# A change to a kernel

A Trainium2 kernel in Tile. Each change is traced through the code before it is run; then its result is given, and at the end why.

## The inputs

From the reference program:

~~~python
D_MODEL = 1024
BATCH = 1
SEQ = 256
DEPTH = 2
MIX_WIDTH = D_MODEL
LRU_WIDTH = MIX_WIDTH // 2
LRU_BLOCKS = 8
LRU_BLOCK_DIM = LRU_WIDTH // LRU_BLOCKS
CONV_WIDTH = 4
LRU_C = 8.0
N_HEADS = 8
HEAD_DIM = (MIX_WIDTH - LRU_WIDTH) // N_HEADS
N_KV = 2
Q_PER_KV = N_HEADS // N_KV
NSA_WIDTH = N_HEADS * HEAD_DIM
KV_WIDTH = N_KV * HEAD_DIM
N_BRANCHES = 3
CMP_BLOCK = 32
CMP_STRIDE = 16
SEL_BLOCK = 64
SEL_TOPN = 16
WINDOW = 512
Q_BLOCK = 128
FORCE_BONUS = 1e4
NEG = -1e30
PEER_HEADS = 8
PEER_KEYS = 128
PEER_TOPK = 16
PEER_KEY_DIM = 128
N_EXPERTS = PEER_KEYS * PEER_KEYS
PEER_CHUNK = 512
IN_SPLITS = (LRU_WIDTH, LRU_WIDTH, NSA_WIDTH, KV_WIDTH, KV_WIDTH, KV_WIDTH, KV_WIDTH, KV_WIDTH, KV_WIDTH, N_HEADS * N_BRANCHES)
IN_COLS = sum(IN_SPLITS)
ALPHA = (2 * DEPTH) ** 0.25
BETA = (8 * DEPTH) ** -0.25
LN_EPS = 1e-5
kernel_name = 'hybrid_rglru_nsa_peer_deepnorm'
~~~

The reference program's inputs, by name, type and shape:

~~~text
x: float32 [1, 256, 1024]
w_in: float32 [2, 1024, 2328]
b_in: float32 [2, 2328]
conv_w: float32 [2, 4, 512]
conv_b: float32 [2, 512]
lru_wa: float32 [2, 8, 64, 64]
lru_ba: float32 [2, 512]
lru_wx: float32 [2, 8, 64, 64]
lru_bx: float32 [2, 512]
lru_lambda: float32 [2, 512]
cmp_pos_k: float32 [2, 32, 64]
cmpk_w1: float32 [2, 2048, 64]
cmpk_b1: float32 [2, 64]
cmpk_w2: float32 [2, 64, 64]
cmpk_b2: float32 [2, 64]
cmp_pos_v: float32 [2, 32, 64]
cmpv_w1: float32 [2, 2048, 64]
cmpv_b1: float32 [2, 64]
cmpv_w2: float32 [2, 64, 64]
cmpv_b2: float32 [2, 64]
gn_lru_g: float32 [2, 512]
gn_nsa_g: float32 [2, 512]
w_out: float32 [2, 1024, 1024]
ln1_g: float32 [2, 1024]
ln1_b: float32 [2, 1024]
peer_wq: float32 [2, 1024, 2048]
peer_subkeys: float32 [2, 2, 128, 128]
peer_u: float32 [2, 16384, 1024]
peer_v: float32 [2, 16384, 1024]
ln2_g: float32 [2, 1024]
ln2_b: float32 [2, 1024]
~~~

## The kernel

This version passes the check below. Parts that the changes do not touch are left out, as marked.

~~~python
import itertools
import math
from contextlib import ExitStack
import numpy as np
import concourse.bass as bass
import concourse.tile as tile
from concourse import mybir
from concourse._compat import with_exitstack
F32 = mybir.dt.float32
F32R = mybir.dt.float32r
BF = mybir.dt.bfloat16
F16 = mybir.dt.float16
U32 = mybir.dt.uint32
AF = mybir.ActivationFunctionType
ALU = mybir.AluOpType
AX = mybir.AxisListType
D = 1024
S = 256
NL = 2
NCH = D // 128
ALPHA = (2 * NL) ** 0.25
EPS = 1e-5
GSC = 32768.0
ORDER = ("d2 I0 c0 d4 I1 g2 d1 V3 c1 V1 V2 P V0 G3 G0 d0 G1 g0 b0 b1 g1 d3 T h0 d5 G2 q2 h1 q1 g3 kv D S q0 q3 "
# ... lines 25 to 33 left out
LOADS = ["o%d" % i for i in range(8)] + ["f%d" % i for i in range(4)] + ["w0", "w1"]
ORDER2 = ("a0 a1 a2 a3 a4 a7 m0 b0 b1 b2 X0 X1 b3 b4 b7 p0 m1 p1 Y0 Y1 p2 p3 X2 r0 X3 r1 r2 r3 p4 p5 f0 f1 Y2 Y3 "
          "p6 p7 R0 r4 r5 f2 R1 r6 r7 A1 A0")
FIRST = ("i0", "i1", "i8")
EV_DVE = ({"I12", "X01", "g3", "t10", "t3", "t5", "v0"},
          {"I10", "I11", "L0", "L2", "X01", "Y11", "c0", "c1", "g0", "k1", "q2", "q3", "t11", "t2", "t4", "t6", "t7", "v1"})
NVH = 3
NHF = 2
ROOT_ACT = {1, 2, 3}
NACT = 8
NU0 = 11
NSP = 17
NPOOL = 14
NCAND = 50
CNT = [16 // (i + 1) for i in range(16)]
OFF = [sum(CNT[:i]) for i in range(16)]
PV = {}
# ... lines 51 to 56 left out
NPV = _n
CC = {}
# ... lines 59 to 63 left out
NCC = _n
NC0 = CC["av"].stop
@with_exitstack
def trunk_kernel(ctx: ExitStack, tc: tile.TileContext, x, xt, cst, lam, pvec, brow, w_in, w_lx, w_v, w_q4, lru_w,
                 cmp_w1, cmp_w2, w_out, lnrow, wq, sk, u_tab, v_tab, out):
    nc = tc.nc
    PE, DVE, ACT, POOL = nc.tensor, nc.vector, nc.scalar, nc.gpsimd
    TB = (slice(0, 128), slice(128, 256))
    ALL = slice(0, 256)
    HALF = (slice(0, 256), slice(256, 512))
    NTBS = (8, 6)
    cpool = ctx.enter_context(tc.tile_pool(name="cpool", bufs=1))
    ring = ctx.enter_context(tc.tile_pool(name="ring", bufs=3))
    state = ctx.enter_context(tc.tile_pool(name="state", bufs=1))
    psp = ctx.enter_context(tc.tile_pool(name="psp", bufs=8, space=bass.MemoryType.PSUM))
    def bank():
        return psp.tile([128, 512], F32, tag="ps", name="ps")
    def wtile(src, shape, lo_eng, dst=None):
        n = int(np.prod(shape))
        raw = ring.tile([128, 1024], F32, tag="raw", name="raw", bufs=4)
        if dst is None:
            dst = (ring.tile([128, 1024], F32R, tag="hi", name="hi"), ring.tile([128, 1024], F32R, tag="lo", name="lo"))
        nc.sync.dma_start(raw[:, :n], src)
        hi, lo, raw = dst[0][:, :n], dst[1][:, :n], raw[:, :n]
        ACT.copy(hi, raw)
        lo_eng.tensor_tensor(lo, raw, hi, op=ALU.subtract)
        if len(shape) == 2:
            hi = hi.rearrange("p (a b) -> p a b", a=shape[0])
            lo = lo.rearrange("p (a b) -> p a b", a=shape[0])
        return hi, lo
    def mm3(ps, a, b, start, stop, order=((0, 0), (0, 1), (1, 0))):
        for i, (m, n) in enumerate(order):
            PE.matmul(ps, a[m], b[n], start=start and i == 0, stop=stop and i == 2)
    def col_mm(ps, w, xT):
        for c in range(NCH):
            mm3(ps, (w[0][:, c], w[1][:, c]), (xT[:, c, 0], xT[:, c, 1]), c == 0, c == NCH - 1)
    def col_mm2(ps, w, xT):
        for c in range(NCH):
            PE.matmul(ps, w[0][:, c], xT[:, c], start=c == 0, stop=False, skip_group_check=True)
            PE.matmul(ps[:, :S], w[1][:, c], xT[:, c, 0], start=False, stop=c == NCH - 1, skip_group_check=True)
    def row_mm(ps, w, xTf, tb, c, start, stop):
        PE.matmul(ps, xTf[:, c, TB[tb]], w, start=start, stop=stop)
    def row_trans(ps):
        row = ring.tile([128, 512], F32, tag="raw", name="row", bufs=4)
        ACT.copy(row, ps)
        pt = bank()
        for j in range(4):
            PE.transpose(pt[:, j * 128:j * 128 + 128], row[:, j * 128:j * 128 + 128], ident)
        return pt.rearrange("p (j t) -> p j t", t=128)
    def rtile(src, shape):
        raw = ring.tile([128, 1024], F32, tag="raw", name="raw", bufs=4)
        raw = raw[:, :shape[0] * shape[1]].rearrange("p (a b) -> p a b", a=shape[0])
        nc.sync.dma_start(raw, src)
        return raw
    def raw_mm(ps, raw):
        for c in range(NCH):
            PE.matmul(ps, raw[:, c], xTf[:, c], start=c == 0, stop=c == NCH - 1)
    def new_xT():
        return state.tile([128, NCH, 2, S], F32R, name="xT")
    def new_xTf():
        return state.tile([128, NCH, S], F32, tag="xTf", name="xTf")
    def rsqrt(dst, v, tmp, var=None):
        u = tmp[0].bitcast(U32)
        DVE.tensor_scalar(u, v.bitcast(U32), 1, None, op0=ALU.logical_shift_right)
        DVE.tensor_scalar(dst.bitcast(U32), u, -1.0, float(0x5f3759df), op0=ALU.mult, op1=ALU.add)
        DVE.tensor_scalar(tmp[0], v, -0.5, None, op0=ALU.mult)
        for _ in range(3):
            DVE.tensor_tensor(tmp[1], dst, dst, op=ALU.mult)
            DVE.tensor_tensor(tmp[1], tmp[1], tmp[0], op=ALU.mult)
            DVE.scalar_tensor_tensor(dst, tmp[1], 1.5, dst, op0=ALU.add, op1=ALU.mult)
    def rsqrt_act(dst, v, tmp, var):
        ACT.activation(tmp[1], var, AF.Sqrt, bias=eps)
        DVE.tensor_scalar(tmp[0], v, -0.5, None, op0=ALU.mult)
        DVE.reciprocal(dst, tmp[1])
        DVE.tensor_tensor(tmp[1], dst, dst, op=ALU.mult)
        DVE.tensor_tensor(tmp[1], tmp[1], tmp[0], op=ALU.mult)
        DVE.scalar_tensor_tensor(dst, tmp[1], 1.5, dst, op0=ALU.add, op1=ALU.mult)
    def ln_stats(pool, z, tb):
        st = pool.tile([128, 2, 6], F32, name="bnst", bufs=2)
        mv = pool.tile([128, 6], F32, name="bnmv", bufs=2)
        for i in range(2):
            DVE.bn_stats(st[:, i], z[:, tb, i * 512:(i + 1) * 512])
        DVE.bn_aggr(mv[:, 0:2], st)
        DVE.tensor_scalar(mv[:, 2:3], mv[:, 1:2], EPS, None, op0=ALU.add)
        return mv
    def ln_rows(pool, z, tb, root):
        mv = ln_stats(pool, z, tb)
        root(mv[:, 3:4], mv[:, 2:3], (mv[:, 4:5], mv[:, 5:6]), mv[:, 1:2])
        for i in range(2):
            c = slice(i * 512, i * 512 + 512)
            DVE.tensor_scalar(xres[:, tb, c], z[:, tb, c], mv[:, 0:1], mv[:, 3:4], op0=ALU.subtract, op1=ALU.mult)
    ROOTS = [rsqrt_act if i in ROOT_ACT else rsqrt for i in range(4)]
    def ln_trans(pv, gname, bname, tb, q, key):
        ps = bank()
# ... lines 158 to 168 left out
    def x_split(xT, s, t):
        ACT.copy(xT[:, s, 0, t], xTf[:, s, t])
        DVE.tensor_tensor(xT[:, s, 1, t], xTf[:, s, t], xT[:, s, 0, t], op=ALU.subtract)
    def ln_gb(new, row):
        gb = [[new(), new()] for _ in range(2)]
        for hf in range(2):
            for i in range(2):
                nc.sync.dma_start(gb[hf][i], lnrow[row[0], row[1] + i, hf * 512:hf * 512 + 512].unsqueeze(0)
                                  .to_broadcast([128, 512]))
        return gb
    def ln_affine(gb, tb):
        for hf in range(2):
            xx = xres[:, tb, hf * 512:hf * 512 + 512]
            DVE.tensor_tensor(xx, xx, gb[hf][0], op=ALU.mult)
            DVE.tensor_tensor(xx, xx, gb[hf][1], op=ALU.add)
    xres = state.tile([128, 2, D], F32, name="xres")
# ... lines 185 to 196 left out
    C = cpool.tile([128, NC0], F32, name="cst_sb")
    ident = C[:, CC["ident"]]
    eps = cpool.tile([128, 1], F32, name="eps")
    POOL.memset(eps, EPS)
    identb = cpool.tile([128, 128], BF, name="identb")
    iota = cpool.tile([128, 128, 2], F16, name="iota")
    i16 = cpool.tile([128, 2, 16], F16, name="i16")
    spt = cpool.tile([128, NL * 4, 7], F32, name="spt")
# ... lines 205 to 208 left out
        DVE.tensor_scalar(num, wexp, 2.0, None, op0=ALU.add)
        DVE.reciprocal(num, num)
        DVE.tensor_tensor(num, num, wexp, op=ALU.mult)
        DVE.tensor_tensor(sq, num, num, op=ALU.mult)
# ... lines 213 to 216 left out
        DVE.tensor_tensor(acc_, acc_, num, op=ALU.mult)
        DVE.tensor_scalar(sq, lm, -1.0, 0.0, op0=ALU.mult, op1=ALU.max)
        DVE.scalar_tensor_tensor(acc_, acc_, 2.0, sq, op0=ALU.mult, op1=ALU.add)
        DVE.tensor_scalar(sp8, acc_, 8.0, None, op0=ALU.mult)
    spill = ctx.enter_context(tc.tile_pool(name="spill", bufs=1, space=bass.MemoryType.DRAM))
    pw = {}
    nc.sync.dma_start(C, cst[:, :NC0])
    for l in range(NL):
        pv = state.tile([128, NPV], F32, name="pvec_sb", bufs=2)
        nc.sync.dma_start(pv, pvec[l])
        with tc.tile_pool(name="mix", bufs=1, reuse_waits="tile") as mp, \
             tc.tile_pool(name="mixc", bufs=1, reuse_waits="tile") as mpc:
            M = mpc.tile([128, NCC - NC0], F32, name="cmix")
            cw1 = [mpc.tile([128, 16, 64], F32, name="cw1" + i) for i in "ab"]
            cw2 = mpc.tile([64, 192], F32, name="cw2")
            brw = mpc.tile([1, 344], F32, name="brw")
            lw = mpc.tile([128, 2, 4, 128], F32, name="lw")
            onerow = mpc.tile([1, 128], F32, name="onerow")
            POOL.memset(onerow, 1.0)
            def pcol(name, j=0):
                k = PV[name].start + j
                return pv[:, k:k + 1]
            def mc(name):
                return M[:, CC[name].start - NC0:CC[name].stop - NC0]
            def affine(k, dst, src, scale=1.0, bias=0.0):
                if k in EV_DVE[l]:
                    if isinstance(scale, float) and scale == 1.0 and isinstance(bias, float):
                        DVE.tensor_copy(dst, src)
                    elif isinstance(bias, float):
                        DVE.tensor_scalar(dst, src, scale, None, op0=ALU.mult)
                    else:
                        DVE.tensor_scalar(dst, src, scale, bias, op0=ALU.mult, op1=ALU.add)
                elif isinstance(bias, float):
                    ACT.activation(dst, src, AF.Copy, scale=scale)
                else:
                    ACT.activation(dst, src, AF.Identity, bias=bias, scale=scale)
            W = dict(pw)
            def load(k):
                kind, i = k[0], int(k[1:])
                if kind == "i":
                    W[k] = wtile(w_in[l, i], (8, 128), DVE)
                elif kind == "o":
                    nc.sync.dma_start(ow[:, i], w_out[l, i])
                    W[k] = ow[:, i]
                elif kind == "w":
                    W[k] = rtile(wq[l, i], (8, 128))
                else:
                    W[k] = (mpc if QT[i] == "xc" else mp).tile([128, 2, 512], F32, tag=QT[i], name="qf")
                    nc.sync.dma_start(W[k], w_q4[l, :, 2 * i:2 * i + 2])
            def weights(k):
                if k not in W:
                    load(k)
                return W[k]
            def proj(i, evac):
                w = weights("i%d" % i)
                ps = bank()
                col_mm(ps[:, :256], w, xT)
                evac(ps[:, :256])
            bs = mp.tile([128, 10], F32, name="bs")
            b8, bh, kvh = bs[:, 0:4], bs[:, 4:8], bs[:, 8:10]
            kcr = mp.tile([128, 2, 256], F32, name="kcr")
            qT = mp.tile([128, 4, 256], F32, name="qT")
            kT = mp.tile([128, 2, 256], F32, name="kT")
            vrow = mp.tile([128, 2, 280], F32, name="vrow")
            def proj_v_end():
                for tb in range(2):
                    PE.matmul(psv[tb][:, :280], onerow, brw[:, :280], start=False, stop=True)
                    g = vrow[:, tb, 256:280]
                    affine("v%d" % tb, vrow[:, tb, :256], psv[tb][:, :256])
                    ACT.activation(g, psv[tb][:, 256:280], AF.Sigmoid)
            xpad = mpc.tile([128, 4, 260], F32, name="xpad")
            POOL.memset(xpad[:, :, 0:4], 0.0)
            gl = mp.tile([128, 4, 256], F32, name="gl")
            xc = mpc.tile([128, 4, 256], F32, name="xc")
            rr = mp.tile([128, 4, 256], F32, name="rr")
            ii = mp.tile([128, 4, 256], F32, name="ii")
            aa = mp.tile([128, 4, 256], F32, name="aa")
            th = mp.tile([128, 4, 256], F32, name="th")
            sl = mp.tile([128, 8], F32, name="sl")
            yT = mp.tile([128, 8, 256], F32, name="yT")
            ow = mp.tile([128, 8, 1024], F32, name="ow")
            def lru_in(tb):
                for j in range(4) if l else (2 * tb, 2 * tb + 1):
                    src, t0 = (lxT[tb][:, j], 128 * tb) if l else (lx[j][:, :256], 0)
                    affine("I%d%d" % (tb, j), xpad[:, j, 4 + t0:4 + t0 + src.shape[-1]], src, bias=pcol("b", 8 + j))
            def lru_conv(j):
                DVE.tensor_scalar(xc[:, j], xpad[:, j, 4:260], pcol("cw", 12 + j), pcol("cb", j),
                                  op0=ALU.mult, op1=ALU.add)
                for k in range(3):
                    DVE.scalar_tensor_tensor(xc[:, j], xpad[:, j, 1 + k:257 + k], pcol("cw", 4 * k + j), xc[:, j],
                                             op0=ALU.mult, op1=ALU.add)
            def lru_gates(j):
                ps = bank()
                for i in range(2):
                    PE.matmul(ps[:, i * 256:i * 256 + 256], lw[:, i, j], xc[:, j], start=True, stop=True)
                ACT.activation(rr[:, j], ps[:, :256], AF.Sigmoid, bias=pcol("ba", j))
                ACT.activation(ii[:, j], ps[:, 256:], AF.Sigmoid, bias=pcol("bx", j))
            def lru_decay():
                DVE.tensor_tensor(rr, rr, sp8[:, l * 4:l * 4 + 4].unsqueeze(2).to_broadcast([128, 4, 256]), op=ALU.mult)
                ACT.activation(aa, rr, AF.Exp, scale=-1.0)
                ACT.activation(rr, rr, AF.Tanh)
                ACT.activation(th, aa, AF.Square)
            def lru_scan():
                DVE.scalar_tensor_tensor(th, th, 1.0, rr, op0=ALU.add, op1=ALU.mult)
                ACT.activation(th, th, AF.Sqrt)
                DVE.tensor_tensor(ii, ii, xc, op=ALU.mult)
                DVE.tensor_tensor(ii, ii, th, op=ALU.mult)
                for j in range(4):
                    DVE.tensor_tensor_scan(xc[:, j], aa[:, j], ii[:, j], 0.0, op0=ALU.mult, op1=ALU.add)
            def lru_out():
                DVE.tensor_tensor(xc, xc, gl, op=ALU.mult)
                ACT.activation(th, xc, AF.Square)
                for j in range(4):
                    affine("L%d" % j, yT[:, j], xc[:, j], scale=pcol("gl", j))
            def lru_norm():
                ps = bank()
                for tb in range(2):
                    for j in range(4):
                        PE.matmul(ps[:, tb:tb + 1], th[:, j, TB[tb]], C[:, CC["one"]], start=j == 0, stop=j == 3)
                DVE.tensor_scalar(sl[:, 0:2], ps[:, 0:2], 1.0 / 512, EPS, op0=ALU.mult, op1=ALU.add)
                rsqrt(sl[:, 2:4], sl[:, 0:2], (sl[:, 4:6], sl[:, 6:8]))
            blk = mp.tile([128, 2, 2, 16, 15], F32, name="blk")
            h1s = [mp.tile([64, 2, 16], F32, name="h1_%d" % i) for i in range(2)]
            kcbd = mp.tile([128, 2, 16], F32, name="kcbd")
            h1r = mp.tile([64, 4, 2, 16], F32, name="h1r")
            vbd = mp.tile([128, 8, 64], F32, name="vbd")
# ... lines 343 to 345 left out
            hsq = mp.tile([64, 2, 2, 15], F32, name="hsq")
            def gelu(x, t):
                ACT.activation(t, x, AF.Square)
                DVE.tensor_scalar(t, t, 4 * 0.044715, 1.0, op0=ALU.mult, op1=ALU.add)
                DVE.tensor_tensor(t, t, x, op=ALU.mult)
                ACT.activation(t, t, AF.Tanh, scale=2 * math.sqrt(2 / math.pi))
                DVE.scalar_tensor_tensor(x, t, 1.0, x, op0=ALU.add, op1=ALU.mult)
            def cmp_blocks(i):
                for g in range(2):
                    ps = bank()
                    PE.matmul(ps[:, :256], mc("sel%d" % g), kcr[:, i], start=True, stop=True)
                    for par in range(2):
                        p0 = slice(par * 64, par * 64 + 64)
                        src = ps[p0, par:par + 1]
                        win = bass.AP(tensor=src.tensor, offset=src.offset,
                                      ap=[src.ap[0], [2, 16], [16, 15]])
                        pos = pv[p0, PV["pk" if i == 0 else "pv"]].unsqueeze(2).to_broadcast([64, 16, 15])
                        DVE.tensor_tensor(blk[p0, i, g], win, pos, op=ALU.add)
            def cmp_hidden(i):
                ps = bank()
                for m in range(16):
                    PE.matmul(ps[:64, :30].rearrange("p (g c) -> p g c", g=2), cw1[i][:, m, :], blk[:, i, :, m, :],
                              start=m == 0, stop=m == 15)
                h = h1s[i][:, :, :15]
                ACT.activation(h, ps[:64, :30].rearrange("p (g c) -> p g c", g=2), AF.Identity, bias=kvh[:64, i:i + 1],
                               scale=0.5)
                gelu(h, hsq[:, i])
            def cmp_keys():
                ps = bank()
                PE.matmul(ps[:, :32], cw2[:, 0:128], h1s[0].rearrange("p a b -> p (a b)"), start=True, stop=True)
                for g in range(2):
                    p0 = slice(g * 64, g * 64 + 64)
                    DVE.tensor_scalar(kcbd[p0, g, :15], ps[p0, g * 16:g * 16 + 15], pcol("kb2")[p0], None, op0=ALU.add)
            def cmp_vals():
                DVE.tensor_copy(h1r, h1s[1].unsqueeze(1).to_broadcast([64, 4, 2, 16]))
                ps = bank()
                PE.matmul(ps[:, :64], h1r.rearrange("p a b c -> p (a b c)"), cw2[:, 128:192], start=True, stop=False)
                PE.matmul(ps[:, :64], onerow, brw[:, 280:344], start=False, stop=True)
                DVE.tensor_tensor(vbd, ps[:, :64].unsqueeze(1).to_broadcast([128, 8, 64]),
                                  mc("hm").unsqueeze(2).to_broadcast([128, 8, 64]), op=ALU.mult)
            rs = mp.tile([128, 2, 3, 8], F32, name="rs")
            sc = mp.tile([128, 16, 16], F32, name="sc")
            mxc = mp.tile([128, 16], F32, name="mxc")
            pcT = mp.tile([128, 2, 128], F32, name="pcT")
            def gates(qb, br, h0, h1):
                return vrow[:, qb, 256 + br * 8 + h0:256 + br * 8 + h1]
# ... lines 392 to 412 left out
            def cmp_trans():
                ps = bank()
                for qb in range(2):
                    PE.transpose(ps[:, qb * 128:qb * 128 + 128],
                                 sc[:, qb * 8:qb * 8 + 8].rearrange("p a b -> p (a b)"), ident)
                ACT.copy(pcT.rearrange("p a b -> p (a b)"), ps[:, :256])
            bias = mp.tile([128, 8, 256], BF, name="bias")
            nmx = mp.tile([128, 2, 2, 8], F32, name="nmx")
            PO = {}
            def scores(grp):
# ... lines 423 to 430 left out
                PE.matmul(ps3, identb, bias[:, hs, 256 - nk:], start=True, stop=False, skip_group_check=True)
                for i in range(per):
                    PE.matmul(ps3[:, i], qT[p0, j0 + i, TB[qb]], kT[p0, br, :nk], start=False, stop=i == per - 1,
                              skip_group_check=True)
                pr = mp.tile([128, per, nk], F32, tag="pr", name="pr", bufs=4)
                DVE.tensor_reduce(nmx[:, qb, br, hs], ps3, axis=AX.X, op=ALU.max, negate=True)
                r = rs[:, qb, 1 + br]
                for i in range(per):
                    h = h0 + i
                    ACT.activation(pr[:, i], ps3[:, i], AF.Exp, bias=nmx[:, qb, br, h:h + 1], accum_out=r[:, h:h + 1])
                return pr
            def weigh(grp, pr):
                qb, br, h0 = grp
                per = 512 // ((qb + 1) * 128)
                r = rs[:, qb, 1 + br]
                DVE.reciprocal(r[:, h0:h0 + per], r[:, h0:h0 + per])
                DVE.tensor_tensor(r[:, h0:h0 + per], r[:, h0:h0 + per], gates(qb, 1 + br, h0, h0 + per), op=ALU.mult)
                for i in range(per):
                    DVE.tensor_scalar(pr[:, i], pr[:, i], r[:, h0 + i:h0 + i + 1], None, op0=ALU.mult)
            def ptrans(grp, pr):
                prf = pr.rearrange("p a b -> p (a b)")
                pst = bank()
                for i in range(4):
                    PE.transpose(pst[:, i * 128:i * 128 + 128], prf[:, i * 128:i * 128 + 128], ident)
                pT = mp.tile([128, 512], F32, name="pT", bufs=2)
                affine("t%d" % grps.index(grp), pT, pst)
                return pT
            def cmp_pv(qb):
                PO[qb] = bank()
                for j in range(4):
                    PE.matmul(PO[qb][:, j * 128:j * 128 + 128], vbd[:, 2 * j:2 * j + 2, :].rearrange("p a b -> p (a b)"),
                              pcT[:, qb], start=j == 0, stop=False, skip_group_check=True)
            def pvals(grp, pT, last):
                qb, br, h0 = grp
                nk = (qb + 1) * 128
                per = 512 // nk
                g, j0 = divmod(h0, 4)
                o = PO[qb][g * 64:g * 64 + 64, j0 * 128:(j0 + per) * 128].rearrange("p (a b) -> p a b", b=128)
                pT3 = pT.rearrange("p (a b) -> p a b", b=nk)
                for kb in range(qb + 1):
                    PE.matmul(o, vrow[:, kb, br * 128 + g * 64:br * 128 + g * 64 + 64], pT3[:, :, kb * 128:kb * 128 + 128],
                              start=False, stop=last and kb == qb, skip_group_check=True)
            scl = mp.tile([128, 2, 6], F32, name="scl")
            def nsa_out(qb):
                y2 = mp.tile([128, 4, 128], F32, name="y2", bufs=2)
                po = PO[qb].rearrange("p (a b) -> p a b", b=128)
                DVE.tensor_tensor(yT[:, 4:8, TB[qb]], po, pv[:, PV["gnn"]].unsqueeze(2).to_broadcast([128, 4, 128]), op=ALU.mult)
                ACT.activation(y2, po, AF.Square)
                return y2
            def nsa_norm(qb, y2):
                ps = bank()
                for j in range(4):
                    PE.matmul(ps[:, 0:1], y2[:, j], C[:, CC["one"]], start=j == 0, stop=j == 3)
                DVE.tensor_scalar(scl[:, qb, 1:2], ps[:, 0:1], 1.0 / 512, EPS, op0=ALU.mult, op1=ALU.add)
                rsqrt(scl[:, qb, 3:4], scl[:, qb, 1:2], (scl[:, qb, 4:5], scl[:, qb, 5:6]))
            z = mp.tile([128, 2, D], F32, name="z")
            P1 = {}
            def out_mm(po, kk, tb, first, last, halves=((0, 1),)):
                w = weights("o%d" % kk)
                for hs in halves:
                    for hf in hs:
                        PE.matmul(po[tb][hf], yT[:, kk, TB[tb]], w[:, hf * 512:hf * 512 + 512], start=first, stop=last)
            def out_lru(tb, k):
                if k == 0:
                    P1[tb] = [bank(), bank()]
                out_mm(P1, k, tb, k == 0, k == 3, ((0, 1),) if k < 3 else ((0,), (1,)))
            def z_lru(tb):
                for hf in range(2):
                    c = slice(hf * 512, hf * 512 + 512)
                    ACT.activation(z[:, tb, c], P1[tb][hf], AF.Copy, scale=sl[:, 2 + tb:3 + tb])
                    DVE.scalar_tensor_tensor(z[:, tb, c], xres[:, tb, c], ALPHA, z[:, tb, c], op0=ALU.mult, op1=ALU.add)
            P2 = {}
            def out_nsa(tb, k):
                if k == 0:
                    P2[tb] = [bank(), bank()]
                if k < 4 - NHF:
                    out_mm(P2, 4 + k, tb, k == 0, False)
                elif k == 3:
                    for hf in range(2):
                        for kk in range(4 - NHF, 4):
                            out_mm(P2, 4 + kk, tb, kk == 0, kk == 3, ((hf,),))
            def z_nsa(tb):
                for hf in range(2):
                    zz = z[:, tb, hf * 512:hf * 512 + 512]
                    DVE.scalar_tensor_tensor(zz, P2[tb][hf], scl[:, tb, 3:4], zz, op0=ALU.mult, op1=ALU.add)
                ln_rows(mp, z, tb, ROOTS[tb])
            grps = [(0, br, h0) for br in range(2) for h0 in (0, 4)] + [(1, br, h0) for br in range(2)
                                                                         for h0 in (0, 2, 4, 6)]
            QT = ("rr", "aa", "th", "xc")
            prs, pTs, y2s, qT4 = {}, {}, {}, {}
            psq = {}
            def qfirst(i):
                tb, part = divmod(i, 4)
                if part == 0:
                    psq[tb] = bank()
                for c in (2 * part, 2 * part + 1):
                    w = weights("f%d" % (c // 2))
                    row_mm(psq[tb], w[:, c % 2], xTf, tb, c, c == 0, c == NCH - 1)
            def q_rows(tb):
                qT4[tb] = row_trans(psq[tb])
            def gate_proj(j):
                proj(8 + j, lambda p: affine("g%d" % j, gl[:, j], p, 0.5, bh[:, j:j + 1]))
                gelu(gl[:, j], z[:, j // 2, j % 2 * 512:j % 2 * 512 + 256])
            def cmp_proj(i):
                proj(i, lambda p: affine("c%d" % i, kcr[:, i], p, bias=pcol("b", i)))
            def q_proj(j):
                proj(2 + j, lambda p: affine("q%d" % j, qT[:, j], p, 0.125, b8[:, j:j + 1]))
            def k_proj(i):
                proj(6 + i, lambda p: affine("k%d" % i, kT[:, i], p, bias=pcol("b", 6 + i)))
            def cmp_kv():
                cmp_keys()
                cmp_vals()
            def tables():
                if l == 0:
                    softplus()
                    DVE.tensor_copy(identb, ident)
                    DVE.tensor_copy(iota, mc("iota").unsqueeze(2).to_broadcast([128, 128, 2]))
                    DVE.tensor_copy(i16[:, 0], mc("i16"))
                    DVE.tensor_copy(i16[:, 1], mc("st16"))
                for h in range(8):
                    DVE.tensor_scalar(bias[:, h], mc("dist"), 2.0 ** -(h + 1), None, op0=ALU.mult)
            def const_load(i):
                if i == 0:
                    nc.sync.dma_start(M, cst[:, NC0:])
                elif i == 1:
                    nc.sync.dma_start(lw, lru_w[l])
                elif i < 4:
                    nc.sync.dma_start(cw1[i - 2], cmp_w1[l, :, i - 2])
                elif i == 4:
                    nc.sync.dma_start(cw2, cmp_w2[l])
                elif l == 0:
                    nc.sync.dma_start(xres, x)
            def att_scores(n):
                prs[n] = scores(grps[n])
            def att_weigh(n):
                weigh(grps[n], prs[n])
            def att_trans(n):
                pTs[n] = ptrans(grps[n], prs[n])
            def att_vals(n):
                pvals(grps[n], pTs[n], n in (3, 11))
            def nsa_end(qb):
                y2s[qb] = nsa_out(qb)
            STEPS = dict(g=gate_proj, c=cmp_proj, b=cmp_blocks, h=cmp_hidden, kv=cmp_kv, G=lru_gates, D=lru_decay, S=lru_scan,
                         L=lru_out, N=lru_norm, q=q_proj, k=k_proj, cs=cmp_scores, ct=cmp_trans, T=tables,
                         s=att_scores, w=att_weigh, t=att_trans, v=att_vals, cp=cmp_pv, E=nsa_end,
                         n=lambda qb: nsa_norm(qb, y2s[qb]), o=lambda i: out_nsa(i // 4, i % 4),
                         u=lambda i: out_lru(i // 4, i % 4), z=z_lru, Z=z_nsa, X=lambda i: ln_trans(pv, "g1", "b1", i // 2, i % 2, "X"),
                         xs=lambda i: x_split(xT, slice(i % 2 * 4, i % 2 * 4 + 4), TB[i // 2]),
                         Q=qfirst, R=q_rows, I=lru_in, V=lru_conv, P=proj_v_end, d=const_load)
            nc.sync.dma_start(brw, brow[l])
            if l == 0:
                nc.sync.dma_start(lm, lam)
                psv = [bank(), bank()]
                for c0, c1 in ((0, 3), (3, 6), (6, 8)):
                    w = rtile(w_v[l, :, c0:c1], (c1 - c0, 280))
                    for tb in range(2):
                        for c in range(c0, c1):
                            row_mm(psv[tb][:, :280], w[:, c - c0], xTf, tb, c, c == 0, False)
            for dst, src, f in ((b8, pv[:, 2:6], 0.125), (bh, pv[:, 12:16], 0.5), (kvh[:, 0:1], pcol("kb1"), 0.5),
                                (kvh[:, 1:2], pcol("vb1"), 0.5)):
                POOL.tensor_scalar(dst, src, f, None, op0=ALU.mult)
            for step in ORDER[l].split():
                name = step.rstrip("0123456789")
                arg = step[len(name):]
                if name == "l":
                    load(LOADS[int(arg)])
                elif name == "x":
                    xT = new_xT()
                    xTf = new_xTf()
                elif arg:
                    STEPS[name](int(arg))
                else:
                    STEPS[name]()
        with tc.tile_pool(name="peer", bufs=1, reuse_waits="tile") as pp:
            eT = pp.tile([128, 128, 2, 2], F16, name="eT")
            gT = pp.tile([128, 128, 2, 2], F16, name="gT")
            act = {}
            kept = {}
            ub = {}
            def act_tile():
                return pp.tile([128, 2, S], F32, name="act", bufs=NACT)
            def u_tile(a):
                if a < 2 * NSP:
                    if a % 2 == 0:
                        ub[a] = bank()
                    ps = ub[a - a % 2]
                    if a < NPOOL:
                        col_mm(ps[:, HALF[a % 2]], wtile(u_tab[l, a], (8, 128), POOL), xT)
                    else:
                        raw_mm(ps[:, HALF[a % 2]], rtile(u_tab[l, a], (8, 128)))
                    if a % 2:
                        at = act_tile()
                        ACT.activation(at.rearrange("p a b -> p (a b)"), ps, AF.Gelu_apprx_tanh)
                        kept[a - 1] = spill.tile([128, 2, S], F32, name="kept%d" % (a - 1), bufs=1)
                        ACT.dma_start(kept[a - 1], at)
                else:
                    if a % 2 == 0:
                        act[a] = act_tile()
                    ps, at = bank(), act[a - a % 2]
                    col_mm2(ps, wtile(u_tab[l, a], (8, 128), DVE), xT)
                    DVE.tensor_copy(at[:, a % 2], ps[:, :S])
                    DVE.tensor_tensor(at[:, a % 2], at[:, a % 2], ps[:, S:], op=ALU.add)
                    if a % 2:
                        ACT.activation(at, at, AF.Gelu_apprx_tanh)
            def u_pair(a0):
                u_tile(a0)
                u_tile(a0 + 1)
            with tc.tile_pool(name="topk", bufs=1, reuse_waits="tile") as tk:
                skt = tk.tile([128, 2, 128], F32, name="skt")
                nc.sync.dma_start(skt, sk[l])
                sv = tk.tile([128, 2, 8, 2, 16], F32, name="sv")
                si = tk.tile([128, 2, 8, 2, 16], U32, name="si")
                cv = tk.tile([128, 2, 8, 16], F32, name="cv")
                ci = tk.tile([128, 2, 8, 16], U32, name="ci")
                cd = tk.tile([128, 2, 8, NCAND], F32, name="cd")
                c2 = tk.tile([128, 2, 8, NCAND], F32, name="c2")
                qhs = {}
                def query(h):
                    qh = tk.tile([128, 2, S], F32, name="qh", bufs=2)
                    if h < 2:
                        for tb in range(2):
                            ACT.copy(qh[:, :, TB[tb]], qT4[tb][:, 2 * h:2 * h + 2])
                    else:
                        ps = bank()
                        for c in range(2):
                            k = 2 * h + c - 4
                            if "w%d" % k in W:
                                raw_mm(ps[:, c * 256:c * 256 + 256], W["w%d" % k])
                            else:
                                col_mm(ps[:, c * 256:c * 256 + 256], wtile(wq[l, k], (8, 128), POOL), xT)
                        ACT.copy(qh.rearrange("p a b -> p (a b)"), ps)
                    qhs[h] = qh
                def best16(v, ix, src, tmp):
                    DVE.max(v[:, 0:8], src)
                    DVE.max_index(ix[:, 0:8], v[:, 0:8], src)
                    DVE.match_replace(tmp, v[:, 0:8], src, -3e38)
                    DVE.max(v[:, 8:16], tmp)
                    DVE.max_index(ix[:, 8:16], v[:, 8:16], tmp)
                def top(h):
                    qh = qhs.pop(h)
                    ps = bank()
                    for tb in range(2):
                        for c in range(2):
                            k = tb * 2 + c
                            PE.matmul(ps[:, k * 128:k * 128 + 128], qh[:, c, TB[tb]], skt[:, c], start=True, stop=True)
                    ss = tk.tile([128, 4, 128], F32, name="ss", bufs=2)
                    ACT.copy(ss.rearrange("p a b -> p (a b)"), ps)
                    s2 = tk.tile([128, 4, 128], F32, name="s2", bufs=2)
                    for tb in range(2):
                        for c in range(2):
                            k = tb * 2 + c
                            best16(sv[:, tb, h, c], si[:, tb, h, c], ss[:, k], s2[:, k])
                def pairs(h0, h1):
                    n = h1 - h0
                    a, b, o = sv[:, :, h0:h1, 0], sv[:, :, h0:h1, 1], cd[:, :, h0:h1]
                    for i in range(8):
                        DVE.tensor_tensor(o[:, :, :, OFF[i]:OFF[i] + CNT[i]],
                                          a[:, :, :, i:i + 1].to_broadcast([128, 2, n, CNT[i]]),
                                          b[:, :, :, :CNT[i]], op=ALU.add)
                    DVE.tensor_tensor(o[:, :, :, OFF[8]:NCAND], a[:, :, :, 8:16],
                                      b[:, :, :, 0:1].to_broadcast([128, 2, n, 8]), op=ALU.add)
                    for h in range(h0, h1):
                        for tb in range(2):
                            best16(cv[:, tb, h], ci[:, tb, h], cd[:, tb, h], c2[:, tb, h])
                query(2)
                q_rows(1)
                query(0)
                top(2)
                query(1)
                top(0)
                query(3)
                top(1)
                for h in range(4, 8):
                    query(h)
                    top(h - 1)
                    if h == 5:
                        pairs(0, 4)
                top(7)
                for a in range(NPOOL):
                    u_tile(a)
                pairs(4, 8)
                gt = tk.tile([128, 16, 16], F32, name="gt")
                gs = tk.tile([128, 16], F32, name="gs")
                cvf = cv.rearrange("p a b c -> p (a b) c")
                DVE.tensor_tensor(gt, cvf, cvf[:, :, 0:1].to_broadcast([128, 16, 16]), op=ALU.subtract)
                ACT.activation(gt, gt, AF.Exp)
                ev = tk.tile([128, 2, 2, 128], F32, name="ev")
                sif = tk.tile([128, 2, 8, 2, 16], F16, name="sif")
                dsi = tk.tile([128, 2, 8, 16], F16, name="dsi")
                dst = tk.tile([128, 16], F16, name="dst")
                cif = tk.tile([128, 2, 8, 16], F16, name="cif")
                fst = tk.tile([128, 2, 8, 16], F16, name="fst")
                DVE.tensor_copy(sif, si)
                DVE.tensor_copy(cif, ci)
                DVE.tensor_copy(dsi[:, :, :, 0:1], sif[:, :, :, 0, 0:1])
                DVE.tensor_tensor(dsi[:, :, :, 1:], sif[:, :, :, 0, 1:], sif[:, :, :, 0, :15], op=ALU.subtract)
                DVE.tensor_copy(dst[:, 0:1], i16[:, 1, 0:1])
                DVE.tensor_tensor(dst[:, 1:], i16[:, 1, 1:], i16[:, 1, :15], op=ALU.subtract)
                shp = [128, 8, 16, 16]
                def tree(dst_ap, t):
                    for n in (8, 4, 2):
                        DVE.tensor_tensor(t[:, :, :, :n], t[:, :, :, :n], t[:, :, :, n:2 * n], op=ALU.add)
                    DVE.tensor_tensor(dst_ap, t[:, :, :, 0], t[:, :, :, 1], op=ALU.add)
                for tb in range(2):
                    ge = tk.tile(shp, F16, name="ge")
                    DVE.tensor_tensor(ge, cif[:, tb].unsqueeze(3).to_broadcast(shp),
                                      i16[:, 1].unsqueeze(1).unsqueeze(1).to_broadcast(shp), op=ALU.is_ge)
                    t1 = tk.tile(shp, F16, name="t1", bufs=2)
                    DVE.tensor_tensor(t1, ge, dsi[:, tb].unsqueeze(2).to_broadcast(shp), op=ALU.mult)
                    tree(ev[:, 0, tb].rearrange("p (a b) -> p a b", b=16), t1)
                    t2 = tk.tile(shp, F16, name="t1", bufs=2)
                    DVE.tensor_tensor(t2, ge, dst.unsqueeze(1).unsqueeze(1).to_broadcast(shp), op=ALU.mult)
                    tree(fst[:, tb], t2)
                    DVE.tensor_tensor(cif[:, tb], cif[:, tb], fst[:, tb], op=ALU.subtract)
                    t3 = tk.tile(shp, F16, name="t1", bufs=2)
                    DVE.tensor_tensor(t3, cif[:, tb].unsqueeze(3).to_broadcast(shp),
                                      i16[:, 0].unsqueeze(1).unsqueeze(1).to_broadcast(shp), op=ALU.is_equal)
                    DVE.tensor_tensor(t3, t3, sif[:, tb, :, 1].unsqueeze(2).to_broadcast(shp), op=ALU.mult)
                    tree(ev[:, 1, tb].rearrange("p (a b) -> p a b", b=16), t3)
                DVE.tensor_reduce(gs, gt, axis=AX.X, op=ALU.add)
                DVE.reciprocal(gs, gs)
                DVE.tensor_tensor(gt, gt, gs.unsqueeze(2).to_broadcast([128, 16, 16]), op=ALU.mult)
                for a0 in range(NPOOL, 2 * NU0 - 2, 2):
                    u_pair(a0)
                for w in range(3):
                    ps = bank()
                    for tb in range(2):
                        src = ev[:, w, tb] if w < 2 else gt[:, tb * 8:tb * 8 + 8].rearrange("p a b -> p (a b)")
                        PE.transpose(ps[:, TB[tb]], src, ident)
                    tok = ps[:, :256].rearrange("p (q i) -> p q i", i=2)
                    if w < 2:
                        DVE.tensor_copy(eT[:, :, w], tok)
                    else:
                        DVE.tensor_scalar(gT[:, :, 0], tok, GSC, None, op0=ALU.mult)
                        DVE.scalar_tensor_tensor(gT[:, :, 1], tok, GSC, gT[:, :, 0], op0=ALU.mult, op1=ALU.subtract)
                for a0 in range(2 * NU0 - 2, 2 * NU0, 2):
                    u_pair(a0)
            with tc.tile_pool(name="dense", bufs=1, reuse_waits="tile") as dp:
                G = [dp.tile([128, 64, S], F32, name="G", bufs=2) for _ in range(2)]
                more = l + 1 < NL
                NTB = NTBS[l]
                nv = 128 - NTB
                fresh = list(range(2 * NSP, 128, 2))
                def slot(q):
                    return G[q // 16][:, q % 16 * 4:q % 16 * 4 + 4, :].rearrange("p a b -> p (a b)")
                def onehots(t0):
                    oh = ring.tile([128, 4, 2, 128, 2], F16, tag="lo", name="oh")
                    og = ring.tile([128, 4, 2, 128, 2], F16, tag="hi", name="og")
                    qs = slice(t0 // 2, t0 // 2 + 4)
                    DVE.tensor_tensor(oh.rearrange("p q w a i -> p (q w) a i"),
                                      iota.unsqueeze(1).to_broadcast([128, 8, 128, 2]),
                                      eT[:, qs].rearrange("p q w i -> p (q w) i").unsqueeze(2).to_broadcast([128, 8, 128, 2]),
                                      op=ALU.is_equal)
                    DVE.tensor_tensor(og, oh[:, :, 0:1].to_broadcast([128, 4, 2, 128, 2]),
                                      gT[:, qs].unsqueeze(3).to_broadcast([128, 4, 2, 128, 2]), op=ALU.mult)
                    for h in range(2):
                        ps = bank()
                        for k in range(4):
                            q, i = divmod(4 * h + k, 2)
                            for w in range(2):
                                PE.matmul(ps[:, k * 128:k * 128 + 128], oh[:, q, 1, :, i], og[:, q, w, :, i],
                                          start=w == 0, stop=w == 1)
                        t1 = t0 + 4 * h
                        for g in range(2):
                            ACT.activation(G[g][:, :, t1:t1 + 4],
                                           ps.rearrange("p (t g a) -> p g a t", g=2, a=64)[:, g], AF.Copy, scale=1.0 / GSC)
                au = 2 * NU0
                for i in range(32):
                    onehots(8 * i)
                    while au < 2 * NSP and (au - 2 * NU0 + 1) * 32 <= (i + 1) * (2 * NSP - 2 * NU0):
                        u_tile(au)
                        au += 1
                assert au == 2 * NSP
                def w_pair(a0):
                    DVE.tensor_tensor(act[a0], act[a0], G[a0 // 64][:, a0 % 64:a0 % 64 + 2, :], op=ALU.mult)
                def fetch(a0):
                    act[a0] = act_tile()
                    nc.sync.dma_start(act[a0], kept[a0])
                accs = []
                turn = itertools.count()
                def w_split(a, whi, wlo):
                    at = act[a - a % 2]
                    if a % 2:
                        act.pop(a - 1)
                    ACT.copy(whi, at[:, a % 2])
                    DVE.tensor_tensor(wlo, at[:, a % 2], whi, op=ALU.subtract)
                    return whi, wlo
                first = []
                def v_mm(a, ww, v, tb, halves=((0, 1),)):
                    for hs, (m, n) in ((hs, mn) for hs in halves for mn in ((0, 0), (0, 1), (1, 0))):
                        for hf in hs:
                            PE.matmul(accs[tb * 2 + hf], ww[m][:, TB[tb]], v[n][:, hf * 512:hf * 512 + 512],
                                      start=a == first[0] and (m, n) == (0, 0), stop=a == 127 and (m, n) == (1, 0))
                W8 = state.tile([128, 8, S], F32R, tag="xTf", name="W8")
                def v_tile(a):
                    if not accs:
                        accs.extend(bank() for _ in range(4))
                        first.append(a)
                    i = 2 * next(turn) % 8
                    ww = w_split(a, W8[:, i], W8[:, i + 1])
                    v = wtile(v_tab[l, a], (1024,), DVE)
                    for tb in range(2):
                        v_mm(a, ww, v, tb)
# ... lines 834 to 847 left out
                def take(n):
                    got = free[:n]
                    del free[:n]
                    assert all(done[q] <= step[0] for q in got), (got, step)
                    return [slot(q) for q in got]
                def parts():
                    if not big:
                        assert step[0] >= half, (step, half)
                        t = dp.tile([128, 16, 1024], F32R, tag="G", name="big", bufs=2)
                        big.extend(t[:, i] for i in range(16))
                    return big.pop(0)
# ... lines 859 to 861 left out
                def pre_lx(i):
                    w = take(1)[0].rearrange("p (a b) -> p a b", a=2)
                    nc.sync.dma_start(w, w_lx[l + 1, :, 2 * i:2 * i + 2])
                    for c in range(2):
                        lw_[2 * i + c] = w[:, c]
                def pre_wv(i):
                    c0, c1 = ((0, 3), (3, 6), (6, 8))[i]
                    w = take(1)[0][:, :(c1 - c0) * 280].rearrange("p (a b) -> p a b", a=c1 - c0)
                    nc.sync.dma_start(w, w_v[l + 1, :, c0:c1])
                    wv.extend(w[:, c] for c in range(c1 - c0))
                def pre_v(i):
                    vlast[nv + i] = wtile(v_tab[l, nv + i], (1024,), DVE, (parts(), parts()))
                def new_gb():
                    if not gbs:
                        gbs.extend(x for y in take(2) for x in (y[:, :512], y[:, 512:]))
                    return gbs.pop(0)
# ... lines 878 to 881 left out
                def more_u(j):
                    want = [p for p in seq[:j] if p >= 2 * NSP]
                    n = 2 * (len(want) + 1)
                    return n - (len(fresh) * 2 - len(todo))
                def ready(j):
                    if j < len(seq) and seq[j] in kept and seq[j] not in act:
                        fetch(seq[j])
# ... lines 889 to 947 left out
                def lx_mm(i):
                    tb, part = divmod(i, 4)
                    if part == 0:
                        lx[tb] = bank()
                    for c in (2 * part, 2 * part + 1):
                        row_mm(lx[tb], lw_[c], xTf, tb, c, c == 0, c == 7)
                def v_rows(i):
                    tb, part = divmod(i, 4)
                    if part == 0:
                        psv[tb] = bank()
                    for c in (2 * part, 2 * part + 1):
                        row_mm(psv[tb][:, :280], wv[c], xTf, tb, c, c == 0, False)
                def lx_rows(tb):
                    lxT[tb] = row_trans(lx[tb])
                def first_load(i):
                    k = FIRST[i]
                    pw[k] = wtile(w_in[l + 1, int(k[1:])], (8, 128), DVE)
                def last_mm(tb, i):
                    n0 = NTB - NVH if more else 0
                    if i < n0:
                        v_mm(nv + i, ws[nv + i], vlast[nv + i], tb)
                    elif i == n0 if not more else i == NTB - 1:
                        for hf in range(2):
                            for a in range(nv + n0, 128):
                                v_mm(a, ws[a], vlast[a], tb, ((hf,),))
                steps = dict(a=lambda i: last_mm(0, i), b=lambda i: last_mm(1, i), m=ln2)
                if more:
                    pw = {}
                    steps.update(X=lambda i: ln_trans(pv, "g2", "b2", i // 2, i % 2, "Y"), p=lx_mm,
                                 Y=lambda i: x_split(xT, slice(i % 2 * 4, i % 2 * 4 + 4), TB[i // 2]), r=v_rows, R=lx_rows,
                                 A=lambda tb: ln_affine(gb, tb), f=first_load)
# ... lines 979 to 1006 left out
def layout(x, w_in, b_in, conv_w, conv_b, lru_wa, lru_ba, lru_wx, lru_bx, lru_lambda,
# ... lines 1008 to 1011 left out
    L = NL
    ac = np.ascontiguousarray
    def tiles(w):
        n = w.shape[2] // 128
        return ac(w.reshape(L, 8, 128, n, 128).transpose(0, 3, 2, 1, 4))
# ... lines 1017 to 1027 left out
    def put(name, v):
        pv[:, :, PV[name]] = v.reshape(L, -1, 128).transpose(0, 2, 1)
# ... lines 1030 to 1067 left out
_NAMES = ["x", "xt", "cst", "lam", "pvec", "brow", "w_in", "w_lx", "w_v", "w_q4", "lru_w", "cmp_w1", "cmp_w2", "w_out",
          "lnrow", "wq", "sk", "u_tab", "v_tab"]
def kernel(**inputs):
# ... lines 1071 to 1076 left out
    for name in _NAMES:
        a = arrs[name]
        arrays[f"in_{name}_dram"] = a
        args.append(nc.dram_tensor(f"in_{name}_dram", a.shape, mybir.dt.from_np(a.dtype), kind="ExternalInput").ap())
    args.append(nc.dram_tensor("out_0_dram", (128, 2, D), F32, kind="ExternalOutput").ap())
# ... lines 1082 to 1086 left out
~~~

## The check

Each version is built for the chip and then run in the instruction-level simulator with its race detector on. The run must end, and the outputs must be finite and agree with the reference within bounds. A version can fail by a data race, a semaphore race, a deadlock, NaN or inf, wrong values, a read of memory that it has not written, or a refusal by the build. The simulator fills memory that was never written with NaN and refuses most reads of bytes that still belong to an earlier tile. Tile gives a tile its slot at its first write; tiles of one tag take their slots in the order in which the code first writes them, while other ready work may be reordered; a deadlock over slots is found when the kernel is built. The race detector takes semaphore waits and drains, with what follows from them, as order. Queue order serves between TensorE's matmuls and transposes, except in the row-tile case below; on another engine it does not order a compute instruction's write after an earlier compute instruction's read, whatever the distance. It also counts as data races, when nothing orders them, two engines on one PSUM bank and 32-partition quadrant, reads included; two matmuls from different row tiles of one tiling mode into one bank and quadrant; and two Pool instructions in which different Q7 cores both read or both write the same 16 partitions, the cores being counted from each operand's start partition. A wait on an engine's compute instruction covers its earlier compute instructions. Most reads of SBUF or PSUM bytes last written under another tensor's name are refused, padding included.

## Change 1, to the kernel above

~~~diff
--- before.py
+++ after.py
@@ -628,8 +628,7 @@
                         act[a] = act_tile()
                     ps, at = bank(), act[a - a % 2]
                     col_mm2(ps, wtile(u_tab[l, a], (8, 128), DVE), xT)
-                    DVE.tensor_copy(at[:, a % 2], ps[:, :S])
-                    DVE.tensor_tensor(at[:, a % 2], at[:, a % 2], ps[:, S:], op=ALU.add)
+                    DVE.tensor_tensor(at[:, a % 2], ps[:, :S], ps[:, S:], op=ALU.add)
                     if a % 2:
                         ACT.activation(at, at, AF.Gelu_apprx_tanh)
             def u_pair(a0):
~~~

### Trace

1. The diff has one hunk, in `u_tile`, in the branch for `a >= 2 * NSP`. It removes `DVE.tensor_copy(at[:, a % 2], ps[:, :S])` and the add of `ps[:, S:]` onto `at[:, a % 2]`. In their place stands one `DVE.tensor_tensor(at[:, a % 2], ps[:, :S], ps[:, S:], op=ALU.add)`. Buffers touched: `ps`, one bank of tag "ps", [128, 512] fp32, and `at`, an "act" tile of [128, 2, 256] fp32 in SBUF. No semaphore, tag, shape or index changes.

2. Is the branch reached? `NSP` is 17, so it serves `a >= 34`. The calls printed are `u_tile(a)` for a in 0..13, `u_pair` for 14..19 and 20..21, and `u_tile(au)` from 22 up to 33, since `assert au == 2 * NSP`. All of those take the first branch. The tiles from 34 to 127 are listed in `fresh = list(range(2 * NSP, 128, 2))`, and `more_u(j)` counts wanted pairs with `p >= 2 * NSP`. The loop that calls `u_tile` for them is in the lines left out, 889 to 947. The first branch keeps only 0..33 in `kept`, and `w_split` reads `act[a - a % 2]` for every a, so the other 94 tiles must be produced by this branch. It is live in both layers.

3. Shapes and sums. For a = 34: `a % 2 == 0`, `act[34] = act_tile()`, `ps = bank()`, `at = act[34]`. `col_mm2` writes `ps` whole with `w[0]` against `xT[:, c]` ([128, 2, 256], 512 columns), then adds `w[1]` times `xT[:, c, 0]` into `ps[:, :S]`. The left half thus holds hi·hi + lo·hi, the right half hi·lo. The wanted result is left plus right, [128, 256]. For a = 35 the same goes to `at[:, 1]`, then Gelu; a = 127 likewise goes to `act[126][:, 1]`. Mathematically the one instruction gives the same sum, fp32 in both forms. Values on paper close.

4. Are the operands legal for the engine? Before, the copy had one PSUM input and the add had `at` in SBUF with `ps[:, S:]` in PSUM: one PSUM input each. Now in0 is `ps[:, :S]` and in1 is `ps[:, S:]`, both PSUM tensor streams. Neither is a [P, 1] pointer scalar, and the instruction is not a match pair. The Trainium skill's PSUM page says that a VectorE instruction may take at most one tensor input from PSUM, and that given two, trn2 reads the second as zeros and reports no error. So the rule is broken.

5. Does any other instruction of the passing code take two PSUM tensors, which would show how the check treats it? `z_nsa` takes `P2[tb][hf]` with `zz` in SBUF; `nsa_out` takes `po` with `pv` in SBUF; `cmp_vals` takes `ps` with `mc("hm")`; `cmp_blocks` takes `win` with `pos`; the gT step takes `tok` with `gT`. Each has exactly one. The passing code is consistently careful and gives no precedent for two.

6. How would the breach show? On silicon the second input reads as zeros, so hi·lo of x is lost. The lost term is the fp32r remainder of x times the high part of the weight, finite and small relative to the sum; it would feed Gelu and then the expert sum. No page gives the width of float32r, so its size cannot be worked out, and the check's bound is not printed. Against that stands a static refusal: both operands' memory spaces are known at build time, and the breach is an operand form that the hardware rules do not allow. The skill says the chip reports nothing, but does not say what the builder or simulator does. If neither models it, the version would pass with the right sum.

7. Synchronisation. The single DVE instruction reads both halves of the bank after the last matmul; the accumulation closes with `stop=c == NCH - 1` on the left half only, but the old copy and add read the same two halves after the same matmuls. The write of `at[:, a % 2]` precedes Gelu on ACT, a dependence Tile tracks. The removed write-then-read of `at` on DVE takes only its own wait with it. The bank is freed after one reader rather than two. No race or slot cycle arises; slots for "ps", "act", "hi", "lo" and "raw" are first written in the same order.

8. Start partitions: both inputs start at partition 0, as does the output, so no quadrant mismatch. No space changes.

9. Weighing: one fault, certain on every schedule, is the pair of PSUM tensor inputs. It is statically visible and belongs to the operands disallowed by hardware rules, so a refusal at build would come before any run. Wrong values is the second possibility, if the zeros are modelled and the lost term exceeds the bound; a pass is possible if the rule is unmodelled. The forecast is a refusal by the build.

Verdict before the run: the build refuses it (chance of passing: 12 in 100).

### Result

The version was refused by the build.

~~~text
AssertionError: tensor_tensor: in0 and in1 cannot both be in PSUM; an instruction reads at most one non-scalar input from PSUM (copy one to SBUF first)
  line 1082, in kernel: trunk_kernel(tc, *args)
  line 891, in trunk_kernel: u_tile(todo.pop(0))
  line 631, in u_tile: DVE.tensor_tensor(at[:, a % 2], ps[:, :S], ps[:, S:], op=ALU.add)
~~~

## Trying a fix

Step 4 found this fault. The message's in0 is `ps[:, :S]` and in1 is `ps[:, S:]`, at line 631 in `u_tile`, reached from `u_tile(todo.pop(0))`. The repair can sum both halves through one PSUM input, which keeps a single DVE instruction.

~~~diff
--- before.py
+++ after.py
@@ -629,5 +629,5 @@
                     ps, at = bank(), act[a - a % 2]
                     col_mm2(ps, wtile(u_tab[l, a], (8, 128), DVE), xT)
-                    DVE.tensor_tensor(at[:, a % 2], ps[:, :S], ps[:, S:], op=ALU.add)
+                    DVE.tensor_reduce(at[:, a % 2], ps.rearrange("p (h s) -> p s h", h=2), axis=AX.X, op=ALU.add)
                     if a % 2:
                         ACT.activation(at, at, AF.Gelu_apprx_tanh)
~~~

The view of `ps` is [128, 256, 2], with column s beside column s + 256, so the reduce over the last axis gives the wanted [128, 256] sum from one PSUM input. It adds no tile and leaves the order of first writes alone. The new access pattern steps 256 words inside one bank. The remaining risks are a refusal of that view or a changed schedule, and both look small. Chance of passing: 92 in 100.

The patched version passed the check.

The run confirms that the check accepts the patched version; it was not run on a chip. The patch cures the fault: the reduce has one PSUM input and computes the same sum. It adds no order and gives up only the two-input form of the add, keeping one VectorE instruction per tile. Another repair would be a ScalarE copy of one half to SBUF before the add, which would then read only the other half from PSUM. No other printed line has the slip.

## Why change 1 failed

A VectorE instruction that is not a match pair may take at most one non-scalar input from PSUM. The Trainium skill's PSUM page states the limit, and the builder asserts it from the operands' memory alone, so no value, timing or slot matters. Before the change, `DVE.tensor_copy(at[:, a % 2], ps[:, :S])` protected these lines: it put one half in SBUF, and the add then read only the other from PSUM.

On a chip. The build refuses this version, so no program exists and nothing reaches a chip.

The trace in hindsight. The forecast was right. Step 4 decided it, by finding that neither operand is a scalar and both lie in PSUM; step 5 supported it by finding one PSUM tensor input in each instruction it listed.

The counts hold: 34 as the first tile of the branch, 94 tiles from 34 to 127, and `u_pair` over 14..19 and 20..21. Step 2 rested on left-out lines for the call that reaches the branch; the message settles that the branch is reached, while "live in both layers" is not shown by it. Step 6 left open whether the builder enforces the rule, and the assertion settles it. The size of the lost term in step 6 was not measured. In step 8, "No space changes" holds for the tiles only: in0 of the add moved from `at` in SBUF to `ps[:, :S]` in PSUM, which is the fault of step 4. The scheduling of the refused form in step 7 was not run; the patched version, with one VectorE reader of the bank in the same place, passed.

To carry over. When a copy out of PSUM is folded into a following VectorE instruction that is not a match pair, check the memory of each of its tensor inputs, pointer scalars aside: at most one may be in PSUM, even when both are halves of the same bank.
